# Decoder stack with latent, sliding-window, forget-gated and top-k selected attention

A Trainium2 kernel in raw Bass, and a series of changes to it. Each change is traced through the code, then its result is given.

The kernel keeps transposed activations in SBUF and splits the fp32 operands of its projections and scores into a high and a low part, so that PE forms those products from several matmuls. PE puts projection groups alternately into two PSUM banks and raises `grp`; ACT and DVE each keep their own group counter, evacuate the high and low parts, and raise `bank_free`. Attention runs head by head: PE scores, ACT exponentiates in the two `SB` buffers inside `PB`, PE transposes, ACT copies the result into `PT`, and PE mixes with values in V or V_odd. SP, ACT and Pool issue the DMAs, and hand-placed semaphores order everything. A relative-bias table is made once, expanded into the DRAM tensor `scratch`, and loaded into `G` for a later layer.

## The inputs

The reference program's inputs, by name, type and shape:

~~~text
x: float32 [1, 512, 1024]
ln_g: float32 [4, 1024]
ln_b: float32 [4, 1024]
mla_w_in: float32 [2, 1024, 1696]
mla_q_norm: float32 [2, 384]
mla_w_q_up: float32 [2, 384, 1536]
mla_kv_norm: float32 [2, 256]
mla_w_kv_up: float32 [2, 256, 2048]
mla_w_out: float32 [2, 1024, 1024]
swa_w_in: float32 [1, 1024, 2560]
swa_sinks: float32 [1, 16]
swa_w_out: float32 [1, 1024, 1024]
fox_w_in: float32 [1, 1024, 4112]
fox_b_f: float32 [1, 16]
fox_w_out: float32 [1, 1024, 1024]
p_2: float32 [1, 1, 512, 256]
rel_bias_2: float32 [8, 32]
g_mix_pre_2: float32 [1, 1024]
w_in_2: float32 [1, 1024, 3144]
conv_w_2: float32 [1, 3, 256]
pool_w_2: float32 [1, 4, 64, 64]
pool_scale_2: float32 [1, 256]
w_out_2: float32 [1, 1024, 1024]
g_mix_post_2: float32 [1, 1024]
g_ffn_pre_2: float32 [1, 1024]
w_gate_up_2: float32 [1, 1024, 5632]
w_down_2: float32 [1, 2816, 1024]
g_ffn_post_2: float32 [1, 1024]
g_ple_2: float32 [1, 1024]
w_ple_gate_2: float32 [1, 1024, 1024]
w_ple_proj_2: float32 [1, 256, 1024]
~~~

## The kernel

This version passes the check below. Parts that the changes do not touch are left out, as marked.

~~~python
from contextlib import ExitStack
import numpy as np
import concourse.bass as bass
from concourse import mybir
F32 = mybir.dt.float32
F32R = mybir.dt.float32r
I32 = mybir.dt.int32
ALU = mybir.AluOpType
ACT = mybir.ActivationFunctionType
P = 128
S = 512
T = S // P
D = 1024
KD = D // P
DEPTH = 4
ALPHA = (2 * DEPTH) ** 0.25
LN_EPS = 1e-5
RMS_EPS = 1e-6
NEG = -1e30
BIG = 1e32
HD = 64
HEADS = 16
GROUP = 4
ROPE = 32
QH = HD + ROPE
QR, KVR = 384, 256
MLA_SCALE = float(QH) ** -0.5
SCALE = float(HD) ** -0.5
D_FF = 2816
KF = D_FF // P
KF_A = 16
TOPK = min(256, S // 4)
IDX_HEADS = 8
IDX_SCALE = (IDX_HEADS ** -0.5) * (64 ** -0.5)
TAKEN = -3e38
REL_L = 640
BUCKETS = 32
RING = 4
RAW = 3
LEAD = 3
UNIT = 1024
CAUSAL_KEYS = [128, 256, 384, 512]
WINDOW_KEYS = [128, 256, 256, 256]
MLA_GATES = [(5, 6, 7, 0), {1: (1, 2), 2: (3, 4)}]
def reads(src, c0, c1):
    return src[:, c0:c1].rearrange("(k p) n -> p k n", p=P)
def plan_units(w):
    units = []
    def tile(name, src, c0, n=P):
        units.append((name, KD, n, [(None, 0, n, reads(src, c0, c0 + n))], 0))
    def values(src, c0):
        for half in range(2):
            units.append(("v", KD // 2, 256, [(None, 0, 256, reads(src[half * 512:(half + 1) * 512, :], c0, c0 + 256))], 0))
    def rows(name, src, n, first=0):
        for k in range(first, first + n):
            units.append((name, 1, D, [(0, 0, D, src[k * P:(k + 1) * P, :])], 0))
    def mla(j):
        w_in, wq, wkv = w["mla_w_in"][j], w["mla_w_q_up"][j], w["mla_w_kv_up"][j]
        for i in range(5):
            tile("c", w_in, i * P)
        units.append(("krope", KD, P, [(None, 0, QH, reads(w_in, QR + KVR - HD, QR + KVR + ROPE))], 1))
        def gate(i):
            tile("gate", w_in, QR + KVR + ROPE + i * P)
        def queries(h):
            units.append(("q_up", QR // P, 2 * P,
                          [(None, i * P, QH, reads(wq, (h + i) * QH, (h + i + 1) * QH)) for i in range(2)], 1))
        for i in MLA_GATES[0]:
            gate(i)
        for g in range(HEADS // GROUP):
            queries(GROUP * g)
            for i in MLA_GATES[1].get(g, ()):
                gate(i)
            loads = []
            for k in range(KVR // P):
                src = wkv[k * P:(k + 1) * P, g * 512:(g + 1) * 512].rearrange("p (h c) -> p h c", c=2 * HD)
                loads += [(k, 0, 256, src[:, :, 0:HD]), (k, 256, 256, src[:, :, HD:2 * HD])]
            units.append(("kv_up", KVR // P, 512, loads, 0))
            queries(GROUP * g + 2)
        rows("out", w["mla_w_out"][j], KD)
# ... lines 80 to 128 left out
def build(nc, w, consts, out):
    units = plan_units(w)
    ctx = ExitStack()
    with ctx:
        def sb(name, shape, dt=F32):
            return ctx.enter_context(nc.sbuf_tensor(name, shape, dt))
        def sem(name):
            return ctx.enter_context(nc.semaphore(name))
# ... lines 137 to 140 left out
        V = sb("V", [P, T, 256])
        VV = [V, sb("V_odd", [P, T, 256])]
        G = sb("G", [P, 8, S])
        PB = sb("PB", [P, 4096])
# ... lines 145 to 166 left out
        scratch = nc.dram_tensor("rel_scratch", [8, P, REL_L], F32, kind="Internal").ap()
        banks = ctx.enter_context(nc.psum_tensor("banks", [P, 8, S], F32))
        bank = [banks[:, i, :] for i in range(8)]
        S_BANK = [0, 1, 0, 2]
        S_COL = [0, 0, 128, 0]
        PT_BANK = [3, 4, 5, 4]
        PT_COL = [0, 0, 0, 384]
        PROJ = 6
        SB = [PB[:, 0:1280], PB[:, 1280:2560]]
        PT = PB[:, 2560:3840]
        vec = [PB[:, 0:1024], PB[:, 1024:2048]]
        YT = PB[:, 2048:3072]
        HT = PB[:, 3072:4096]
# ... lines 180 to 207 left out
        win_in, tri_in, pool_in, p_in, rel_in, onehot_in, rel_dma = (
            sem(n) for n in ("win_in", "tri_in", "pool_in", "p_in", "rel_in", "onehot_in", "rel_dma"))
        aug_in = [sem(f"aug_in{p}") for p in range(2)]
        diag = sem("diag")
# ... lines 212 to 225 left out
        class Count:
            def __init__(self):
# ... lines 228 to 232 left out
                self.tile = 0
                self.xt = 0
                self.src = 0
                self.own = 0
# ... lines 237 to 251 left out
        def groups_stored(eng, n):
            for b in range(2):
                if (n + 1 - b) // 2:
                    eng.wait_ge(bank_free[b], (n + 1 - b) // 2)
        class Head:
            def __init__(self, q, k, rows, vb, v, keys, scale, bias, dst, gate=None, sink=None, sel=False, packed=0):
                self.q, self.k, self.rows, self.vb, self.v, self.keys, self.scale = q, k, rows, VV[vb], v, keys, scale
                self.bias, self.dst, self.gate, self.sink, self.sel, self.p0 = bias, dst, gate, sink, sel, packed
                self.window = keys is WINDOW_KEYS
                self.at = [sum(keys[:t]) for t in range(T)]
                self.pn = [256, 256, 256, 128] if self.window else [512, 384, 256, 128]
                self.pt = [0, self.pn[0], self.pn[0] + self.pn[1] + 128, self.pn[0] + self.pn[1]]
            def score(self, b, t):
                return SB[b][:, self.at[t]:self.at[t] + self.keys[t]]
            def tiles(self, j):
                return range(j, min(j + 2, T) if self.window else T)
        def causal(h):
            return lambda t: zmask[:, S - CAUSAL_KEYS[t]:S]
# ... lines 270 to 274 left out
        def swa_heads():
            return [Head(i % 4, 4 + i // 4, HD, 0, i // 4 * HD, WINDOW_KEYS, SCALE,
                         lambda t, i=i: misc[:, 256 + 256 * (i % 2) + (128 if t == 0 else 0):512 + 256 * (i % 2)],
                         (OTh, OTl, i // 2, HD * (i % 2)), gate=i // 2, sink=i)
                    for i in range(HEADS)]
        def fox_heads():
            return [Head(i % 4, 4 + i % 4, HD + 2, i // 4 % 2, i % 4 * HD, CAUSAL_KEYS, SCALE, causal(i),
                         (OTh, OTl, i // 2, HD * (i % 2)), gate=i // 2) for i in range(HEADS)]
        def rel_heads():
            return [Head(i % 4, 4 + i % 4, HD, i // 4, i % 4 * HD, CAUSAL_KEYS, SCALE,
                         lambda t, h=(i + 4) % 8: G[:, h, S - CAUSAL_KEYS[t]:S],
                         (OTh, OTl, (6, 4)[i // 4] + i % 4 // 2, HD * (i % 2)), sel=i >= 4) for i in range(8)]
        SEL = [None, misc[:, 0:256], misc[:, 256:640], misc[:, 640:1152]]
        WORK = SEL
        RELU = [PB[:, 896:1408], PB[:, 1408:1920]]
        CONV_A, CONV_H, CONV_Y = PB[:, 1920:2432], PB[:, 2446:2960], PB[:, 2976:3488]
        POOL_B = [PB[:, 1920:2448], PB[:, 2448:2976], PB[:, 2976:3504]]
        POOL_W = [PB[:, 3840 + P * c:3840 + P * (c + 1)] for c in range(2)]
        FZ, FA, FE, FL = (PB[0:HEADS, S * i:S * (i + 1)] for i in range(4))
        FT = PB[:, 2048:2048 + T * HEADS].rearrange("p (t h) -> p t h", t=T)
        TRI = PB[:, 3584:4096]
        REL_1H, REL_V = PB[0:BUCKETS + 1, 3072:3712], PB[0:8, 2048:2688]
        ROT = [misc[ROPE * i:ROPE * (i + 1), 0:2 * S] for i in range(2)]
        DIAG = PB[:, 2560:3584].rearrange("p (a n) -> p a n", n=P)
        SG = [PB[:, 0:512], PB[:, 512:1024]]
        Y3 = V[:, :, :].rearrange("p a b -> p (a b)")
        V2 = V[:, :, :].rearrange("p (c a) b -> p c (a b)", c=2)
        ff_dst = [(QKh, QKl, m) if m < 8 else (OTh, OTl, m - 8) for m in range(KF_A)]
        ff_dst += [(QKh, QKl, m) for m in range(KF - KF_A)]
        CONSTANTS = [(zmask[:, :], consts["zmask"]),
                     (sink[:, :], w["swa_sinks"][0].partition_broadcast(P)),
                     (bf[:, :], w["fox_b_f"]), (pool_s[:, :], w["pool_scale_2"]), (rel_t[0:BUCKETS, :], w["rel_bias_2"]),
                     (conv_w[:, :, :], w["conv_w_2"]), (qg[:, :, 0:3], w["mla_q_norm"]), (qg[:, :, 3:5], w["mla_kv_norm"])]
        N_CST = 16 * len(CONSTANTS)
        @block.tensor
        def _(pe):
            c = Count()
            def three(o, ah, al, bh, bl, first, last):
                nc.tensor.matmul(o, ah, bh, start=first, stop=False, skip_group_check=True)
                nc.tensor.matmul(o, ah, bl, start=False, stop=False, skip_group_check=True)
# ... lines 315 to 325 left out
            def end(mm):
                mm.then_inc(grp, 1)
                c.g += 1
# ... lines 329 to 340 left out
            def head_tile(name, *heads):
                tile(name)
                for h in heads:
                    ready[c.head + h] = c.g
            def values(head=0):
                parts = [unit("v"), unit("v")]
                for half in range(2):
# ... lines 348 to 358 left out
            def attention(heads, between=None):
                a0 = c.head
                def scores(i):
                    hd, a = heads[i], a0 + i
                    r = slice(0, hd.rows)
                    if a in ready:
                        groups_stored(pe, ready[a])
                    if hd.rows == HD + 2 and i % 2 == 0 and i != 2:
                        pe.wait_ge(aug_in[i % 4 // 2], 16 * (4 * (i // GROUP) + (0 if i % 4 else 8)))
                    for t in (0, 2, 1, 3):
                        if t != 2 and a:
                            pe.wait_ge(s_free, 3 * (a - 1) + S_BANK[t] + 1)
                        ts = slice(t * P, (t + 1) * P)
                        ks = slice((t + 1) * P - hd.keys[t], (t + 1) * P)
                        mm = three(bank[S_BANK[t]][:, S_COL[t]:S_COL[t] + hd.keys[t]],
                                   QKh[r, hd.q, ts], QKl[r, hd.q, ts], QKh[r, hd.k, ks], QKl[r, hd.k, ks], True, True)
                        if t:
                            mm.then_inc(s_done, 1)
                def turn(i):
                    hd, a = heads[i], a0 + i
                    pe.wait_ge(p_done, a + 1)
                    for j in (0, 1, 3, 2):
                        if j != 3 and a:
                            pe.wait_ge(t_free, 3 * (a - 1) + j + 1)
                        for t in hd.tiles(j):
                            col = hd.at[t] + j * P - ((t + 1) * P - hd.keys[t])
                            o = (hd.pn[1] if j == 3 else 0) + (t - j) * P
                            mm = nc.tensor.transpose(bank[PT_BANK[j]][:, o:o + P], SB[a % 2][:, col:col + P], ident[:, :])
                        if j != 1:
                            mm.then_inc(t_done, 1)
                def mix(i):
                    hd, a = heads[i], a0 + i
                    o = begin()
                    if a in ready_v:
                        groups_stored(pe, ready_v[a])
                    pe.wait_ge(t_free, 3 * a + 3)
                    for j in range(T):
                        mm = nc.tensor.matmul(o[0:HD, j * P:j * P + hd.pn[j]], hd.vb[:, j, hd.v:hd.v + HD],
                                              PT[:, hd.pt[j]:hd.pt[j] + hd.pn[j]], start=(j == 0), stop=(j == T - 1),
                                              skip_group_check=True)
                    end(mm)
                scores(0)
                for i in range(len(heads)):
                    if i + 1 < len(heads):
                        scores(i + 1)
                    if between:
                        between(i)
                    turn(i)
                    if i:
                        mix(i - 1)
                mix(len(heads) - 1)
                c.head += len(heads)
# ... lines 411 to 420 left out
            def out_rows(name, n, src, first=True, last=True, turned=None, lag=1):
# ... lines 422 to 443 left out
                for t in range(T - lag, T):
                    turn_tile(t, turned)
                pe.wait_ge(xt_lo, c.xt)
            def turn_tile(t, src, ready=None):
                if ready is None:
# ... lines 449 to 452 left out
                for half in range(2):
# ... lines 454 to 457 left out
                    mm.then_inc(xt_done, 1)
                    c.xt += 1
            def of(*tiles):
                return lambda k, ts: (tiles[0][:, k, ts], tiles[1][:, k, ts])
            def mla(j):
                for i in range(5):
                    tile("c")
# ... lines 465 to 467 left out
                for t in range(T):
                    for n, (lo, hi) in enumerate(((0, 3), (3, 5))):
                        for k in range(lo, hi):
                            mm = nc.tensor.matmul(o[:, T * n + t:T * n + t + 1],
                                                  PB[:, S * k + t * P:S * k + (t + 1) * P], ones[:, 0:1],
                                                  start=(k == lo), stop=(k == hi - 1), skip_group_check=True)
                end(mm)
# ... lines 475 to 496 left out
                def keys_values(h0):
                    h, l = unit("kv_up")
                    for pair in range(2):
                        o = begin()
                        for k in range(2):
                            mm = three(o[:, :], h[:, k, pair * P:(pair + 1) * P], l[:, k, pair * P:(pair + 1) * P],
                                       OTh[:, 3 + k, :], OTl[:, 3 + k, :], k == 0, k == 1)
                        end(mm)
# ... lines 505 to 514 left out
                def between(i):
                    g, step = i // GROUP + 1, i % GROUP
                    if g == GROUP:
                        return
                    if step == 0:
                        queries(GROUP * g)
                    if step < len(MLA_GATES[1].get(g, ())):
                        tile("gate")
                    if step == 2:
                        keys_values(GROUP * g)
                    if step == 3:
                        queries(GROUP * g + 2)
                queries(0)
                keys_values(0)
                queries(2)
                pe.wait_ge(kr_done, 6 * (j + 1))
                attention(mla_heads(), between)
                out_rows("out", KD, lambda k, ts: tuple(part[:, o_mla(k)[2], ts] for part in o_mla(k)[:2]), turned=(lambda t: HT) if j else (lambda t: x_tok[:, t, :]),
                         lag=2 if j else 1)
            pe.wait_ge(ident_in, 16)
            for t in range(T):
                turn_tile(t, lambda t: x_tok[:, t, :], (x_in[t], 16))
            pe.wait_ge(xt_lo, c.xt)
            pe.wait_ge(onehot_in, 16)
            pe.wait_ge(cst, N_CST)
            pe.wait_ge(pool_cst, 2)
            for n in range(2):
                o = begin()
                nn = 512 if n == 0 else REL_L - 512
                end(nc.tensor.matmul(o[0:8, 0:nn], rel_t[:, :], REL_1H[:, n * 512:n * 512 + nn], start=True, stop=True))
            mla(0)
            for i in range(2):
                tile("k")
            values()
            def between(i):
                if i < HEADS - GROUP:
                    if i % 2 == 0:
                        head_tile("q", i + GROUP, i + GROUP + 1)
                    else:
                        tile("gate")
            for i in range(GROUP):
                between(i - GROUP)
            attention(swa_heads(), between)
            out_rows("out", KD, of(OTh, OTl), turned=lambda t: x_tok[:, t, :])
            tile("f")
            o = begin()
            pe.wait_ge(fx, 1)
            for t in range(T):
                mm = nc.tensor.transpose(o[:, HEADS * t:HEADS * (t + 1)], FL[:, t * P:(t + 1) * P], ident[0:HEADS, 0:HEADS])
            end(mm)
            o = begin()
            groups_stored(pe, c.g)
# ... lines 567 to 571 left out
            def between(i):
                if i < HEADS - GROUP:
                    h, step = i + GROUP, i % GROUP
                    if step % 2 == 0:
                        head_tile("q", h, h + 1)
                        head_tile("k", h, h + 1)
                    elif step == 1:
                        values(h - 1)
                    else:
                        tile("gate")
                        tile("gate")
# ... lines 583 to 585 left out
            out_rows("out", KD, of(OTh, OTl), turned=lambda t: x_tok[:, t, :])
            mla(1)
            tile("ik")
            h, l = unit("iw")
# ... lines 590 to 614 left out
            for cc in range(2):
                tile("pool")
                o = begin()
                pe.wait_ge(pool_d, cc + 1)
# ... lines 619 to 621 left out
            def between(i):
                if i < GROUP:
                    h, step = i + GROUP, i % GROUP
                    if step % 2 == 0:
                        head_tile("q", h, h + 1)
                        head_tile("k", h, h + 1)
                    elif step == 1:
                        values(h - 1)
            for i in range(GROUP):
                between(i - GROUP)
# ... lines 632 to 676 left out
        NU = len(gone)
        @block.sync
        def _(sp):
            sp.dma_start(ident[:, :], consts["ident"]).then_inc(ident_in, 16)
            for t in range(T):
                sp.dma_start(x_tok[:, t, :], w["x"][0, t * P:(t + 1) * P, :]).then_inc(x_in[t], 16)
# ... lines 683 to 699 left out
        def _(act):
# ... lines 701 to 713 left out
            def advance(n=1):
                for _ in range(n):
                    if not c.early:
                        split(c.u + LEAD)
                    c.early = False
                    c.u += 1
            def vectors(i, *names):
                groups_stored(act, c.g)
                for n, v in enumerate(names):
                    dst = vec[n] if n < 2 else V[:, :, :].rearrange("p a b -> p (a b)")
                    act.dma_start(dst, v.partition_broadcast(P)).then_inc(vec_in[i], 16)
            def group():
                act.wait_ge(grp, c.g + 1)
                c.g += 1
                return bank[PROJ + (c.g - 1) % 2]
            def stored(ins):
                ins.then_inc(bank_free[(c.g - 1) % 2], 1)
            def hi(dst, src, scale=1.0):
                nc.scalar.activation(dst, src, ACT.Copy, scale=scale).then_inc(g_hi, 1)
                c.hi += 1
            def pair(slot):
                o = group()
                hi(QKh[0:HD, slot, :], o[0:HD, :])
                hi(QKh[0:HD, slot + 1, :], o[HD:P, :])
# ... lines 738 to 740 left out
            def rotary(o, slot, nope=True):
# ... lines 742 to 744 left out
                hi(QKh[r, slot, :], o[r, :])
            def values(half, vb=0):
                o = group()
                stored(nc.scalar.activation(VV[vb][:, 2 * half:2 * half + 2, :], o[:, :].rearrange("p (t n) -> p t n", t=2), ACT.Copy))
            def value_units(vb=0):
                advance()
                for half in range(2):
                    values(half, vb)
                advance()
# ... lines 754 to 761 left out
            def attention(heads, between=None):
                a0 = c.head
                def exps(i):
                    hd, a = heads[i], a0 + i
                    b = a % 2
                    act.wait_ge(nb_done, a + 1)
                    for t in range(T):
                        sc = hd.score(b, t)
                        ins = nc.scalar.activation(sc, sc, ACT.Exp, bias=nb[:, b, t:t + 1], scale=hd.scale,
                                                   accum_out=rs[:, b, t:t + 1])
                    if hd.sink is not None:
                        ins = nc.scalar.activation(es[:, b, :], nb[:, b, :], ACT.Exp, bias=sink[:, hd.sink:hd.sink + 1])
                    ins.then_inc(exp_done, 1)
                def turned(i):
                    hd, a = heads[i], a0 + i
                    if i:
                        act.wait_ge(grp, c.g + 1)
                    for n, j in enumerate((0, 1, 2)):
                        act.wait_ge(t_done, 3 * a + n + 1)
                        width = hd.pn[j] + (P if j == 1 else 0)
                        nc.scalar.activation(PT[:, hd.pt[j]:hd.pt[j] + width], bank[PT_BANK[j]][:, 0:width], ACT.Copy)\
                            .then_inc(t_free, 1)
                def store(i):
                    hd = heads[i]
                    h, l, ch, r0 = hd.dst
                    o = group()
                    if hd.gate is None:
                        hi(h[r0:r0 + HD, ch, :], o[0:HD, :])
                    else:
                        from_tmp(h[r0:r0 + HD, ch, :], otmp[r0:r0 + HD, :])
                exps(0)
                for i in range(len(heads)):
                    if between:
                        between(i)
                    if i + 1 < len(heads):
                        if not c.early:
                            early()
                        exps(i + 1)
                    turned(i)
                    if i:
                        store(i - 1)
                store(len(heads) - 1)
                c.head += len(heads)
            def turned_tile(t):
                ts = slice(t * P, (t + 1) * P)
                for half in range(2):
                    act.wait_ge(xt_done, c.xt + 1)
                    c.xt += 1
                    nc.scalar.activation(XTh[:, 4 * half:4 * half + 4, ts],
                                         bank[2 * t + half][:, :].rearrange("p (k n) -> p k n", k=4), ACT.Copy)\
                        .then_inc(xt_hi, 1)
            def layer_tail():
                advance(KD - LEAD)
                c.tile += T
                for t in range(T):
                    if t:
                        turned_tile(t - 1)
                    ln_deviation()
                advance(LEAD)
                turned_tile(T - 1)
# ... lines 822 to 838 left out
            def y_squares(t, last_saved):
                if last_saved and t == T - 1:
                    act.wait_ge(y_sum, 1)
                    src = YT
# ... lines 843 to 852 left out
                for t in range(T + 2):
                    if t < T:
                        if y:
                            y_squares(t, last_saved)
                        else:
                            ln_deviation()
                    if 0 < t <= T:
                        x_squares(t - 1)
                    if t == T + 1:
                        advance(LEAD)
                    if t >= 2:
                        turned_tile(t - 2)
                if not y:
                    c.tile += T
            def mla(j):
                for i in range(5):
                    advance()
                    o = group()
                    if i == 4 and j == 0:
                        act.wait_ge(rel_dma, 16)
                    nc.scalar.activation(PB[:, S * i:S * (i + 1)], o[:, :], ACT.Square).then_inc(sq_done, 1)
                    stored(nc.scalar.activation(G[:, i, :], o[:, :], ACT.Copy))
                advance()
                rotary(group(), 4, nope=False)
                for s in range(3):
                    if s == 0:
                        act.wait_ge(g_hi, c.hi)
                    nc.scalar.activation(QKh[HD:QH, 5 + s, :], QKh[HD:QH, 4, :].bitcast(F32), ACT.Copy).then_inc(kr_done, 1)
                o = group()
                deviation([(0, T, o[:, 0:T], 1.0 / QR, 0), (T, T, o[:, T:2 * T], 1.0 / KVR, 0)])
                for i in MLA_GATES[0][:2]:
                    advance()
                    gate(i)
                c.g += 2
                for i in range(5):
                    act.wait_ge(c_tmp, 5 * j + i + 1)
                    nc.scalar.activation(OTh[:, i, :], G[:, i, :], ACT.Copy).then_inc(c_hi, 1)
                advance()
# ... lines 891 to 899 left out
                def keys_values(h):
                    slots_free(h - 1)
                    advance()
                    for p2 in range(2):
                        pair(4 + 2 * p2)
                    for half in range(2):
                        values(half, h // GROUP % 2)
                def between(i):
                    g, step = i // GROUP + 1, i % GROUP
                    if g == GROUP:
                        return
                    if step == 0:
                        queries(GROUP * g)
                    gates = MLA_GATES[1].get(g, ())
                    if step < len(gates):
                        advance()
                        gate(gates[step])
                    if step == 2:
                        keys_values(GROUP * g)
                    if step == 3:
                        queries(GROUP * g + 2)
                queries(0)
                keys_values(0)
                queries(2)
                attention(mla_heads(), between)
                vectors(3 * j, w["ln_g"][3 * j], w["ln_b"][3 * j], *([w["g_mix_pre_2"][0]] if j else []))
                if j:
                    normed_tail(KD, y=False)
                else:
                    layer_tail()
            for t in range(T):
                turned_tile(t)
            for u in range(LEAD):
                split(u)
            act.wait_ge(pool_cst, 2)
            for n in range(2):
                o = group()
                nn = 512 if n == 0 else REL_L - 512
                stored(nc.scalar.activation(REL_V[:, n * 512:n * 512 + nn], o[0:8, 0:nn], ACT.Copy, scale=1.0 / SCALE))
            groups_stored(act, c.g)
            act.dma_start(scratch, REL_V[:, None, 0:REL_L].to_broadcast([8, P, REL_L])).then_inc(rel_dma, 16)
            mla(0)
            act.wait_ge(xt_lo, c.xt)
            act.dma_start(misc[:, 0:256], consts["window"]).then_inc(win_in, 16)
            for i in range(2):
                advance()
                pair(4 + 2 * i)
            value_units()
            def between(i):
                if i < HEADS - GROUP:
                    advance()
                    if i % 2 == 0:
                        slots_free(i + 1)
                        pair((i + GROUP) % GROUP)
                    else:
                        gate((i + GROUP) // 2)
            for i in range(GROUP):
                between(i - GROUP)
            attention(swa_heads(), between)
            vectors(1, w["ln_g"][1], w["ln_b"][1])
            layer_tail()
            act.wait_ge(xt_lo, c.xt)
            act.dma_start(misc[HD:P, 0:S], consts["rope"]).then_inc(rope_in[1], 16)
            act.dma_start(TRI, consts["tri"]).then_inc(tri_in, 16)
            advance()
            o = group()
            act.wait_ge(cst, N_CST)
            stored(nc.scalar.activation(FZ, o[0:HEADS, :], ACT.Identity, bias=bf[:, 0:1]))
            groups_stored(act, c.g)
            nc.scalar.activation(FA, FZ, ACT.Abs).then_inc(own, 1)
            act.wait_ge(own, c.own + 1)
            nc.scalar.activation(FE, FA, ACT.Exp, scale=-1.0).then_inc(own, 1)
            act.wait_ge(own, c.own + 2)
            nc.scalar.activation(FA, FE, ACT.Ln, bias=1.0).then_inc(own, 1)
            c.own += 3
            o = group()
            stored(nc.scalar.activation(FT, o[:, 0:T * HEADS].rearrange("p (t h) -> p t h", t=T), ACT.Copy))
            o = group()
            hi(OTh[0:HEADS, 7, :], o[0:HEADS, :], scale=1.0 / SCALE)
            hi(OTh[0:HEADS, 6, :], o[0:HEADS, :], scale=-1.0 / SCALE)
# ... lines 980 to 993 left out
            def between(i):
                if i < HEADS - GROUP:
                    h, step = i + GROUP, i % GROUP
                    if step % 2 == 0:
                        slots_free(i + 1)
                        if i >= 0:
                            gate_rows(h // GROUP, step // 2)
                        for slot in (step, 4 + step):
                            advance()
                            pair(slot)
                    elif step == 1:
                        value_units(h // GROUP % 2)
                    else:
                        for n in (h // 2 - 1, h // 2):
                            advance()
                            gate(n)
# ... lines 1010 to 1013 left out
            layer_tail()
            mla(1)
            act.wait_ge(xt_lo, c.xt)
            act.dma_start(V2, consts["counts"]).then_inc(pool_in, 16)
            nc.scalar.activation(PB[:, 3840:4096], zmask[:, 0:256], ACT.Copy).then_inc(own, 1)
            c.own += 1
            act.wait_ge(own, c.own)
# ... lines 1021 to 1023 left out
            for h in range(8):
                src = scratch[h].rearrange("q l -> (q l)")[P - 1:P - 1 + P * (REL_L - 1)]
                act.dma_start(G[:, h, :], src.rearrange("(q l) -> q l", l=REL_L - 1)[:, 0:S]).then_inc(rel_in, 16)
            advance()
            hi(QKh[:, 4, :], group()[:, :])
# ... lines 1029 to 1057 left out
            def between(i):
                if i < GROUP:
                    h, step = i + GROUP, i % GROUP
                    if step % 2 == 0:
                        slots_free(i + 1)
                        for slot in (step, 4 + step):
                            advance()
                            pair(slot)
                    elif step == 1:
                        value_units(h // GROUP % 2)
# ... lines 1068 to 1098 left out
        def _(dve):
# ... lines 1100 to 1104 left out
            def group():
                dve.wait_ge(grp, c.g + 1)
                c.g += 1
                return bank[PROJ + (c.g - 1) % 2]
            def stored(ins):
                ins.then_inc(bank_free[(c.g - 1) % 2], 1)
            def lo(dst, src, h):
                c.hi += 1
                dve.wait_ge(g_hi, c.hi)
                return nc.vector.tensor_tensor(dst, src, h.bitcast(F32), ALU.subtract)
            def pair(slot):
                o = group()
                lo(QKl[0:HD, slot, :], o[0:HD, :], QKh[0:HD, slot, :])
                stored(lo(QKl[0:HD, slot + 1, :], o[HD:P, :], QKh[0:HD, slot + 1, :]))
# ... lines 1119 to 1214 left out
            def low(t):
                ts = slice(t * P, (t + 1) * P)
                for half in range(2):
                    dve.wait_ge(xt_hi, c.xt + 1)
                    c.xt += 1
                    ks = slice(4 * half, 4 * half + 4)
                    nc.vector.tensor_tensor(XTl[:, ks, ts], bank[2 * t + half][:, :].rearrange("p (k n) -> p k n", k=4),
                                            XTh[:, ks, ts].bitcast(F32), ALU.subtract).then_inc(xt_lo, 1)
            def tail(make, norm=None):
                lag = 2 if norm else 1
# ... lines 1225 to 1266 left out
            def rms_tail(n, last_saved=False):
                xt0[0] = c.xt
                def make(t):
                    if t == 0:
# ... lines 1271 to 1274 left out
                    c.tile += 1
                    if last_saved and t == T - 1:
                        dve.wait_ge(y_done, c.tile)
                        nc.vector.tensor_tensor(YT, src, Y3, ALU.add).then_inc(y_sum, 1)
# ... lines 1279 to 1283 left out
                tail(make, lambda t: h_norm(t, vec[1]))
            def mla(j):
                c.g += 5
                dve.wait_ge(rope_in[j], 16)
# ... lines 1288 to 1318 left out
                def keys_values(h):
                    slots_free(h - 1)
                    for p2 in range(2):
                        pair(4 + 2 * p2)
                    c.g += 2
                def between(i):
                    g, step = i // GROUP + 1, i % GROUP
                    if g == GROUP:
                        return
                    if step == 0:
                        queries(GROUP * g)
                    gates = MLA_GATES[1].get(g, ())
                    if step < len(gates):
                        gate(gates[step])
                    if step == 2:
                        keys_values(GROUP * g)
                    if step == 3:
                        queries(GROUP * g + 2)
                queries(0)
                keys_values(0)
                queries(2)
                attention(mla_heads(), between)
                ln_tail(3 * j)
            for t in range(T):
                low(t)
            dve.wait_ge(cst, N_CST)
            dve.wait_ge(ident_in, 16)
            nc.vector.tensor_scalar(nsink[:, :], sink[:, :], -1.0, None, ALU.mult)
            c.g += 2
            mla(0)
            for i in range(2):
                pair(4 + 2 * i)
            c.g += 2
            dve.wait_ge(win_in, 16)
            def between(i):
                if i < HEADS - GROUP:
                    if i % 2 == 0:
                        slots_free(i + 1)
                        pair((i + GROUP) % GROUP)
                    else:
                        gate((i + GROUP) // 2)
            for i in range(GROUP):
                between(i - GROUP)
            attention(swa_heads(), between)
            ln_tail(1)
            c.g += 1
            nc.vector.memset(OTh[32:64, 7, :].bitcast(F32), 1.0).then_inc(fx_m, 1)
            nc.vector.memset(OTl[32:64, 7, :].bitcast(F32), 0.0).then_inc(fx_m, 1)
            dve.wait_ge(own, 3)
            nc.vector.scalar_tensor_tensor(FL, FZ, 0.0, FA, ALU.min, ALU.subtract).then_inc(fx, 1)
            c.g += 1
# ... lines 1370 to 1376 left out
            def between(i):
                if i < HEADS - GROUP:
                    step = i % GROUP
                    if step % 2 == 0:
                        slots_free(i + 1)
                        for slot in (step, 4 + step):
                            pair(slot)
                    elif step == 1:
                        c.g += 2
                    else:
                        gate((i + GROUP) // 2 - 1)
                        gate((i + GROUP) // 2)
# ... lines 1389 to 1391 left out
            ln_tail(2)
            mla(1)
            o = group()
            stored(lo(QKl[:, 4, :], o[:, :], QKh[:, 4, :]))
# ... lines 1396 to 1416 left out
            def top(n):
                for _ in range(min(n, len(rounds))):
                    t = rounds.pop(0)
                    link(nc.vector.max(top8[:, :], WORK[t]))
                    link(nc.vector.match_replace(WORK[t], top8[:, :], WORK[t], TAKEN))
            nc.vector.memset(PB[:, 2446:2448], 0.0)
            for cc in range(2):
                c.g += 1
# ... lines 1425 to 1467 left out
            def between(i):
                if i < GROUP:
                    step = i % GROUP
                    if step % 2 == 0:
                        slots_free(i + 1)
                        for slot in (step, 4 + step):
                            pair(slot)
                            top(3)
                    elif step == 1:
                        c.g += 2
                        top(4)
                    if i == GROUP - 2:
                        top(48)
                        link(nc.vector.tensor_scalar(misc[:, :], misc[:, :], TAKEN / 2, NEG, ALU.is_gt, ALU.mult))
                    elif i >= 0:
                        top(3)
# ... lines 1484 to 1501 left out
                dve.wait_ge(ple_sg, t + 1)
                if t:
                    dve.wait_ge(fin, t)
                dve.wait_ge(y_done, c.tile + min(2 * t + 3, 2 * T))
                for half in range(2):
                    hs = slice(half * S, half * S + S)
                    ins = nc.vector.tensor_tensor(YT[:, hs], bank[2 * t + half][:, :], G[:, 2 * t + half, :], ALU.mult)
                link(ins)
                nc.vector.tensor_tensor(x_tok[:, t, :], x_tok[:, t, :], YT, ALU.add).then_inc(fin, 1)
        @block.gpsimd
        def _(pool):
            for dst, src in CONSTANTS:
                pool.dma_start(dst, src).then_inc(cst, 16)
            pool.memset(eps[:, 0:1], RMS_EPS)
            pool.memset(eps[:, 1:2], LN_EPS)
            pool.memset(ones[:, :], 1.0).then_inc(pool_cst, 1)
            pool.wait_ge(pool_cst, 1)
            pool.memset(rel_t[BUCKETS:BUCKETS + 1, :], 1.0).then_inc(pool_cst, 1)
            pool.dma_start(REL_1H, consts["onehot"]).then_inc(onehot_in, 16)
            pool.dma_start(misc[HD:P, 0:S], consts["rope"]).then_inc(rope_in[0], 16)
            def fix(u):
                if u < NU and units[u][4]:
                    _, nk, ncol, _, _ = units[u]
                    pool.wait_ge(raw_in[u % RAW], raw_at[u])
                    v = w_raw[:, u % RAW, 0:nk * ncol].rearrange("p (a n) -> p a n", n=P)
                    pool.tensor_copy(v[:, :, QH:QH + 16], v[:, :, HD + 16:QH]).then_inc(fixed, 1)
                    pool.tensor_copy(v[:, :, QH + 16:P], v[:, :, HD:HD + 16]).then_inc(fixed, 1)
            pool.wait_ge(pool_cst, 2)
            fix(0)
            for u in range(NU):
                fix(u + 1)
                pool.wait_ge(hi_done, u + 1)
                pool.tensor_tensor(view(w_lo, u, RING), view(w_raw, u, RAW), view(w_hi, u, RING).bitcast(F32),
                                   ALU.subtract).then_inc(lo_done, 1)
_INS = ["x", "ln_g", "ln_b", "mla_w_in", "mla_q_norm", "mla_w_q_up", "mla_kv_norm", "mla_w_kv_up", "mla_w_out",
        "swa_w_in", "swa_sinks", "swa_w_out", "fox_w_in", "fox_b_f", "fox_w_out", "p_2", "rel_bias_2", "g_mix_pre_2",
        "w_in_2", "conv_w_2", "pool_w_2", "pool_scale_2", "w_out_2", "g_mix_post_2", "g_ffn_pre_2", "w_gate_up_2",
        "w_down_2", "g_ffn_post_2", "g_ple_2", "w_ple_gate_2", "w_ple_proj_2"]
def tables():
# ... lines 1541 to 1550 left out
    dist = q + P - np.arange(2 * P)[None, :]
    window = np.where((dist >= 0) & (dist < P), dist, BIG).astype(f)
    counts = np.zeros((P, 2, S), f)
    for i, n in enumerate((2, 4, 8, 16)):
        counts[HD * (i % 2):HD * (i % 2) + HD, i // 2, :] = f(1) / np.minimum(np.arange(S) + 1, n).astype(f)
    d = S - 1 - np.arange(REL_L)
    exact = BUCKETS // 2
    large = exact + (np.log(np.maximum(d, 1).astype(f) / f(exact)) / f(np.log(P / exact)) * f(BUCKETS - exact)).astype(np.int32)
    bucket = np.where(d < exact, np.maximum(d, 0), np.minimum(large, BUCKETS - 1))
    onehot = np.zeros((BUCKETS + 1, REL_L), f)
    onehot[bucket[d >= 0], np.nonzero(d >= 0)[0]] = 1.0
    onehot[BUCKETS, d < 0] = NEG
    return {"ident": np.eye(P, dtype=f), "zmask": zmask, "tri": tri, "rope": rope, "window": window, "counts": counts,
            "onehot": onehot}
def kernel(**inputs):
    cols = {n: np.asarray(inputs[n]) for n in ("mla_q_norm", "mla_kv_norm", "fox_b_f", "pool_scale_2", "rel_bias_2", "conv_w_2")}
# ... lines 1567 to 1575 left out
    nc = _bacc.Bacc("TRN2", target_bir_lowering=False, num_devices=1)
    arrays, w, consts = {}, {}, {}
    for group, names in ((w, {n: inputs[n] for n in _INS}), (consts, tables())):
        for name, value in names.items():
            a = np.ascontiguousarray(value)
            arrays[f"in_{name}_dram"] = a
            group[name] = nc.dram_tensor(f"in_{name}_dram", a.shape, mybir.dt.from_np(a.dtype), kind="ExternalInput").ap()
    out = nc.dram_tensor("out_dram", (1, S, D), F32, kind="ExternalOutput").ap()
    build(nc, w, consts, out)
    r = _run(nc, [arrays], core_ids=[0])
    return r.results[0]["out_dram"]
~~~

## The check

Each version is built for the chip and then run in the instruction-level simulator with its race detector on. The run must end, and the outputs must be finite and agree with the reference within bounds. A version can fail by a data race (a PSUM bank conflict among them), a semaphore race, a deadlock, NaN or inf, wrong values, a read of memory that it has not written, or a refusal by the build. The simulator fills memory that was never written with NaN and refuses most reads of bytes that still belong to an earlier tile.

## Change 1, to the kernel above

~~~diff
--- before.py
+++ after.py
@@ -293,7 +293,7 @@
         FZ, FA, FE, FL = (PB[0:HEADS, S * i:S * (i + 1)] for i in range(4))
         FT = PB[:, 2048:2048 + T * HEADS].rearrange("p (t h) -> p t h", t=T)
         TRI = PB[:, 3584:4096]
-        REL_1H, REL_V = PB[0:BUCKETS + 1, 3072:3712], PB[0:8, 2048:2688]
+        REL_1H, REL_V = VV[1][0:BUCKETS + 1, :, :].rearrange("p a b -> p (a b)")[:, 0:REL_L], VV[1][HD:HD + 8, :, :].rearrange("p a b -> p (a b)")[:, 0:REL_L]
         ROT = [misc[ROPE * i:ROPE * (i + 1), 0:2 * S] for i in range(2)]
         DIAG = PB[:, 2560:3584].rearrange("p (a n) -> p a n", n=P)
         SG = [PB[:, 0:512], PB[:, 512:1024]]
@@ -535,6 +535,10 @@
             for t in range(T):
                 turn_tile(t, lambda t: x_tok[:, t, :], (x_in[t], 16))
             pe.wait_ge(xt_lo, c.xt)
+            mla(0)
+            for i in range(2):
+                tile("k")
+            values()
             pe.wait_ge(onehot_in, 16)
             pe.wait_ge(cst, N_CST)
             pe.wait_ge(pool_cst, 2)
@@ -542,10 +546,6 @@
                 o = begin()
                 nn = 512 if n == 0 else REL_L - 512
                 end(nc.tensor.matmul(o[0:8, 0:nn], rel_t[:, :], REL_1H[:, n * 512:n * 512 + nn], start=True, stop=True))
-            mla(0)
-            for i in range(2):
-                tile("k")
-            values()
             def between(i):
                 if i < HEADS - GROUP:
                     if i % 2 == 0:
@@ -868,8 +868,6 @@
                 for i in range(5):
                     advance()
                     o = group()
-                    if i == 4 and j == 0:
-                        act.wait_ge(rel_dma, 16)
                     nc.scalar.activation(PB[:, S * i:S * (i + 1)], o[:, :], ACT.Square).then_inc(sq_done, 1)
                     stored(nc.scalar.activation(G[:, i, :], o[:, :], ACT.Copy))
                 advance()
@@ -932,20 +930,24 @@
             for u in range(LEAD):
                 split(u)
             act.wait_ge(pool_cst, 2)
+            mla(0)
+            act.wait_ge(xt_lo, c.xt)
+            act.dma_start(misc[:, 0:256], consts["window"]).then_inc(win_in, 16)
+            act.dma_start(REL_1H, consts["onehot"]).then_inc(onehot_in, 16)
+            for i in range(2):
+                advance()
+                pair(4 + 2 * i)
+            value_units()
             for n in range(2):
                 o = group()
                 nn = 512 if n == 0 else REL_L - 512
                 stored(nc.scalar.activation(REL_V[:, n * 512:n * 512 + nn], o[0:8, 0:nn], ACT.Copy, scale=1.0 / SCALE))
             groups_stored(act, c.g)
-            act.dma_start(scratch, REL_V[:, None, 0:REL_L].to_broadcast([8, P, REL_L])).then_inc(rel_dma, 16)
-            mla(0)
-            act.wait_ge(xt_lo, c.xt)
-            act.dma_start(misc[:, 0:256], consts["window"]).then_inc(win_in, 16)
-            for i in range(2):
-                advance()
-                pair(4 + 2 * i)
-            value_units()
+            def rel_rows(h):
+                act.dma_start(scratch[h:h + 1], REL_V[h:h + 1, None, 0:REL_L].to_broadcast([1, P, REL_L])).then_inc(rel_dma, 16)
             def between(i):
+                if i >= 0 and i % 2 == 1:
+                    rel_rows(i // 2)
                 if i < HEADS - GROUP:
                     advance()
                     if i % 2 == 0:
@@ -1344,11 +1346,10 @@
             dve.wait_ge(cst, N_CST)
             dve.wait_ge(ident_in, 16)
             nc.vector.tensor_scalar(nsink[:, :], sink[:, :], -1.0, None, ALU.mult)
-            c.g += 2
             mla(0)
             for i in range(2):
                 pair(4 + 2 * i)
-            c.g += 2
+            c.g += 4
             dve.wait_ge(win_in, 16)
             def between(i):
                 if i < HEADS - GROUP:
@@ -1517,7 +1518,6 @@
             pool.memset(ones[:, :], 1.0).then_inc(pool_cst, 1)
             pool.wait_ge(pool_cst, 1)
             pool.memset(rel_t[BUCKETS:BUCKETS + 1, :], 1.0).then_inc(pool_cst, 1)
-            pool.dma_start(REL_1H, consts["onehot"]).then_inc(onehot_in, 16)
             pool.dma_start(misc[HD:P, 0:S], consts["rope"]).then_inc(rope_in[0], 16)
             def fix(u):
                 if u < NU and units[u][4]:
~~~

The bias-table matmuls, their evacuation and the onehot load move behind mla(0), REL_1H and REL_V move into V_odd, and scratch is written by eight rel_rows DMAs without the rel_dma wait. Two things are to be checked: whether PE, ACT and DVE still count projection groups in one order, and whether every rel_rows DMA ends before V_odd is rewritten and scratch is read.

After `mla(0)`, PE makes two `tile("k")` groups, two value groups and the two `rel_t` groups. ACT takes two `pair(4 + 2 * i)`, two `values` inside `value_units()`, then two `group()` into REL_V. DVE takes two `pair` and adds `c.g += 4`. Each engine counts six in one order, and ACT issues the onehot load before any of the six, so PE's `onehot_in` wait is met. That load overwrites V_odd only after ACT's `store` for the last head of `mla(0)` has taken its mix group, so PE's reads of V_odd there have ended. PE now enters `mla(0)` ahead of its `pool_cst` wait, but it uses `ones` there on the squares that ACT makes behind its own `pool_cst` wait.

`rel_rows` runs at i = 1, 3, ..., 15: eight DMAs, each over 128 rows, hence on 16 engines. Behind them ACT's queue loads `vec[0]`, PB columns 0 to 1023, also on 16 engines. ACT later writes `FZ` into those columns, and the kernel above passes the race detector, so ACT is ordered behind that load by a completion semaphore. The Trainium skill, "DMA: Bandwidth & Descriptors", says such an increment lands only after every earlier write of its engine. The scratch writes and rel_dma increments have therefore landed before `FZ`.

`swa_heads()` uses V only. `value_units(1)` for the fox heads and the loads of `G` stand after `FZ` on ACT.

Verdict: it passes the check.

Result: the version passed the check.

## Change 2, to the kernel above

~~~diff
--- before.py
+++ after.py
@@ -932,6 +932,14 @@
             for u in range(LEAD):
                 split(u)
             act.wait_ge(pool_cst, 2)
+            mla(0)
+            act.wait_ge(xt_lo, c.xt)
+            act.dma_start(misc[:, 0:256], consts["window"]).then_inc(win_in, 16)
+            act.dma_start(REL_1H, consts["onehot"]).then_inc(onehot_in, 16)
+            for i in range(2):
+                advance()
+                pair(4 + 2 * i)
+            value_units()
             for n in range(2):
                 o = group()
                 nn = 512 if n == 0 else REL_L - 512
~~~

On ACT alone, a block with mla(0), the window and onehot loads, two pair calls and value_units is inserted before the evacuation into REL_V. Two things are to be checked: whether each group() on ACT takes the group that PE produces and DVE counts at that place, and whether the DMA into REL_1H is ordered against every other access to those columns of PB.

PE's first two groups come from `rel_t` and REL_1H, ahead of its `mla(0)`, and DVE passes over them with `c.g += 2`. On ACT the inserted `mla(0)` takes them instead: `group()` yields `bank[PROJ]` at i == 0 and the next bank at i == 1. ACT treats both as "c" tiles and squares them with `nc.scalar.activation(PB[:, S * i:S * (i + 1)], o[:, :], ACT.Square)`.

The second group holds table columns 512 to 639. There d = 511 minus the column is negative, so `onehot[BUCKETS, d < 0] = NEG` applies, and Pool set row BUCKETS of `rel_t` to 1.0. All 8 x 128 results are -1e30. Their squares, 1e60, overflow fp32 to inf at i == 1. The first group covers d from 511 to 0 and carries plain bias values.

The DMA into REL_1H stands behind this whole `mla(0)`. A second fault lies before it: `act.wait_ge(rel_dma, 16)` at i == 4 precedes the scratch DMA in ACT's own order. The overflow at i == 1 is met first.

Verdict: it produces NaN or inf.

Result: the version produced NaN or inf.

~~~text
NonfiniteError: dt.float32@banks_set+3584:[[4096, 128], [1, 512]]_acted has 1024 nonfinite elements, 1.5625%
~~~

## Change 3, to the kernel above

~~~diff
--- before.py
+++ after.py
@@ -293,7 +293,7 @@
         FZ, FA, FE, FL = (PB[0:HEADS, S * i:S * (i + 1)] for i in range(4))
         FT = PB[:, 2048:2048 + T * HEADS].rearrange("p (t h) -> p t h", t=T)
         TRI = PB[:, 3584:4096]
-        REL_1H, REL_V = PB[0:BUCKETS + 1, 3072:3712], PB[0:8, 2048:2688]
+        REL_1H, REL_V = VV[1][0:BUCKETS + 1, :, :].rearrange("p a b -> p (a b)")[:, 0:REL_L], VV[1][HD:HD + 8, :, :].rearrange("p a b -> p (a b)")[:, 0:REL_L]
         ROT = [misc[ROPE * i:ROPE * (i + 1), 0:2 * S] for i in range(2)]
         DIAG = PB[:, 2560:3584].rearrange("p (a n) -> p a n", n=P)
         SG = [PB[:, 0:512], PB[:, 512:1024]]
~~~

REL_1H and REL_V move from columns of PB to partitions 0 to 32 and 64 to 71 of V_odd, with the schedule left alone. Two things are to be checked: whether the REL_1H matmuls and the scratch DMA have read V_odd before mla(0) writes values there, and whether an evacuation from partitions 0 to 7 of o into partitions 64 to 71 is sound.

Both REL_1H matmuls finish through `end`, which raises `grp`, and ACT takes each by `group()` before copying `o` into REL_V. `groups_stored(act, c.g)` precedes the scratch DMA, and inside `mla(0)` ACT runs `act.wait_ge(rel_dma, 16)` at i == 4. Values reach V_odd through `values(half, h // GROUP % 2)`: `keys_values(0)` selects V, and V_odd is first selected by `keys_values(GROUP)`, called from `between(2)` of the attention. ACT itself is the writer, and by then it has seen both matmul groups and all 16 increments of the DMA.

REL_V begins at partition HD = 64 while `o[0:8, 0:nn]` begins at 0. The kernel already moves data this way: `store` runs `hi(h[r0:r0 + HD, ch, :], o[0:HD, :])`, with r0 = 64 for odd heads of `rel_heads()`. Input and output each carry their own start partition.

REL_1H starts at partition 0 like `rel_t`, so contraction rows 0 to 32 still line up. Partitions 0 to 32 and 64 to 71 are disjoint, and 4 x 256 = 1024 columns hold the 640 needed.

Verdict: it passes the check.

Result: the version passed the check.

## Change 4, on top of change 1

~~~diff
--- before.py
+++ after.py
@@ -293,7 +293,7 @@
         FZ, FA, FE, FL = (PB[0:HEADS, S * i:S * (i + 1)] for i in range(4))
         FT = PB[:, 2048:2048 + T * HEADS].rearrange("p (t h) -> p t h", t=T)
         TRI = PB[:, 3584:4096]
-        REL_1H, REL_V = VV[1][0:BUCKETS + 1, :, :].rearrange("p a b -> p (a b)")[:, 0:REL_L], VV[1][HD:HD + 8, :, :].rearrange("p a b -> p (a b)")[:, 0:REL_L]
+        REL_1H, REL_V = PB[0:BUCKETS + 1, 3072:3712], PB[0:8, 2048:2688]
         ROT = [misc[ROPE * i:ROPE * (i + 1), 0:2 * S] for i in range(2)]
         DIAG = PB[:, 2560:3584].rearrange("p (a n) -> p a n", n=P)
         SG = [PB[:, 0:512], PB[:, 512:1024]]
@@ -960,6 +960,7 @@
             attention(swa_heads(), between)
             vectors(1, w["ln_g"][1], w["ln_b"][1])
             layer_tail()
+            act.wait_ge(rel_dma, 16 * 8)
             act.wait_ge(xt_lo, c.xt)
             act.dma_start(misc[HD:P, 0:S], consts["rope"]).then_inc(rope_in[1], 16)
             act.dma_start(TRI, consts["tri"]).then_inc(tri_in, 16)
~~~

REL_1H and REL_V return to columns of PB, and ACT waits for rel_dma to reach 128 after the layer_tail that follows attention(swa_heads(), between). Two things are to be checked: whether the eight rel_rows calls raise rel_dma to that count before the wait, and whether REL_V's columns hold the bias rows until each rel_rows DMA has read them, given SB and PT.

`rel_rows` is called at i = 1, 3, ..., 15 of the sixteen heads. Eight calls of 16 make 128, and all precede `act.wait_ge(rel_dma, 16 * 8)` in ACT's order, so the count is right.

REL_V is `PB[0:8, 2048:2688]`. `SB[1]` is columns 1280 to 2559 and `PT` is 2560 to 3839. Head 1 uses b = 1; WINDOW_KEYS give `at` = 0, 128, 384, 640, so its Exp at t == 3 writes columns 1920 to 2175 on every partition. ACT runs `exps(1)` at step 0, then `turned(0)`, whose waits are for head 0's `t_done`. Step 1 opens with `between(1)`, which issues `rel_rows(0)` over columns 2048 to 2687.

The Trainium skill, "PSUM — Partial Sum Buffer", says a sequencer waits for earlier instructions to be dispatched, not completed. Nothing between that Exp and the DMA waits for the Exp, so the DMA's read races with its write. As a second fault the exponentials replace the bias rows, which would spoil `scratch` even in order; the unordered read is met first.

Verdict: it fails with a data race.

Result: the version failed with a data race.

~~~text
RaceCondition: Single-core race (core 0)
READ(PB) without proper synchronization with prior op WRITE(PB) which is Activation instruction #293, but this READ is only synchronized with Activation instructions through #288. The current op is SDMA packets on HWDGE queue of Activation (qActDynamicHW) engines 0,1,2,3,4,5,6,7,8,9,10,11,12,13,14,15 (#4 on engine 0).
Prior Instruction I-11098 : ACT Activation out=[dt.float32@PB_set+1920:[[4096, 128], [1, 256]], dt.float32@rs_set+7:[[8, 128], [1, 1]]] in=[dt.float32@PB_set+1920:[[4096, 128], [1, 256]], dt.float32@nb_set+7:[[8, 128], [1, 1]], 0.125, 0] func=ActivationFunctionType.Exp 
[cut]
~~~

## Change 5, on top of change 1

~~~diff
--- before.py
+++ after.py
@@ -960,6 +960,7 @@
             attention(swa_heads(), between)
             vectors(1, w["ln_g"][1], w["ln_b"][1])
             layer_tail()
+            act.wait_ge(rel_dma, 16 * 8)
             act.wait_ge(xt_lo, c.xt)
             act.dma_start(misc[HD:P, 0:S], consts["rope"]).then_inc(rope_in[1], 16)
             act.dma_start(TRI, consts["tri"]).then_inc(tri_in, 16)
~~~

ACT gains a wait for rel_dma to reach 128 after the layer_tail that follows the attention over swa_heads(). Two things are to be checked: whether the rel_rows calls that between makes up to that place raise rel_dma to exactly the awaited count, and whether every later write of V_odd and read of scratch is ordered behind the wait.

ACT's `attention` calls `between(i)` for i from 0 to 15 over `swa_heads()`. The line `if i >= 0 and i % 2 == 1:` admits 1, 3, ..., 15, so `rel_rows` gets h = 0 to 7; the four earlier calls with negative i add nothing. Eight DMAs with `.then_inc(rel_dma, 16)` make 8 x 16 = 128. All are issued before `vectors(1, w["ln_g"][1], w["ln_b"][1])` and `layer_tail()`, so they stand ahead of the wait in ACT's own order. Only the full total is awaited, so increments of different DMAs cannot be mistaken for one another, and 128 means all eight have landed.

During the attention the heads use V, because `swa_heads()` passes vb = 0, and `value_units()` before it writes V as well. V_odd is next selected by `value_units(h // GROUP % 2)` for the fox heads, at i == 1 with h = 5, and later by `keys_values` in `mla(1)`. ACT issues both behind the wait. The loads `act.dma_start(G[:, h, :], ...)` that read `scratch` are also ACT's, after `mla(1)`. Every such access follows the completed copies.

Verdict: it passes the check.

Result: the version passed the check.
